# A change to a kernel

A Trainium2 kernel in raw Bass. Each change is traced through the code before it is run; then its result is given, and at the end why.

## The inputs

From the reference program:

~~~python
D_MODEL = 2048
BATCH = 1
SEQ = 256
DEPTH = 2
N_META = 16
N_A = DEPTH // 2
N_B = DEPTH - N_A
HG_KDIM = 128
HG_HEADS = D_MODEL // HG_KDIM
HG_FDIM = HG_HEADS * HG_KDIM
HG_VDIM = D_MODEL // HG_HEADS
CHUNK = 64
FOX_HEADS = 16
FOX_HDIM = D_MODEL // FOX_HEADS
Q_BLOCK = 128
EPS = 1e-6
MASK_VALUE = -1e30
DEPTH_2 = 1
HYENA_WIDTH = 1024
HYENA_ORDER = 2
HYENA_EMB = 33
HYENA_FILTER_HIDDEN = 64
HYENA_FAST_DECAY = 0.3
HYENA_SLOW_DECAY = 1.5
HYENA_TARGET = 1e-2
MLSTM_WIDTH = 1024
MLSTM_HEADS = 4
MLSTM_HEAD_DIM = MLSTM_WIDTH // MLSTM_HEADS
MLSTM_CHUNK = 128
N_MLSTM_GATES = 4 * MLSTM_HEADS
SHORT_CONV = 3
SHORT_CONV_CH = 3 * HYENA_WIDTH + 2 * MLSTM_WIDTH
IN_COLS = SHORT_CONV_CH + 2 * MLSTM_WIDTH + N_MLSTM_GATES + 2 * D_MODEL
FFN_HIDDEN = -(-8 * D_MODEL // (3 * 256)) * 256
RMS_EPS = 1e-6
_drawn_inputs = setup_inputs
def setup_inputs(seed=0):
    out = dict(first_inputs(seed))
    for name, value in second_inputs(seed + 1).items():
        if name != "x":
            out[name + "_2"] = value
    return out
def setup_inputs(seed=0):
    import zlib
    import numpy as np
    out = dict(_drawn_inputs(seed))
    spreads = {}
    factors = {'gamma_lb': 6.844,
     'a_norm': 3.129,
     'a_out_norm': 4.174,
     'kv_norm': 8.0,
     'fox_b_f': 4.451,
     'fox_k_norm': 8.0,
     'b_norm': 8.0,
     'b_q_norm': 8.0,
     'filt_freq1_2': 30.072,
     'filt_freq2_2': 30.968,
     'norm1_w_2': 8.0,
     'w_in_2': 3.483,
     'conv_w_2': 3.466,
     'conv_b_2': 64.0,
     'filt_w1_2': 3.624,
     'filt_b1_2': 4.386,
     'filt_w2_2': 3.616,
     'filt_b2_2': 8.0,
     'filt_w3_2': 3.584,
     'hyena_bias_2': 5.976,
     'mlstm_gate_bias_2': 64.0,
     'w_branch_a_2': 3.52,
     'w_branch_b_2': 64.0,
     'w_out_2': 3.473,
     'norm2_w_2': 64.0,
     'w_gate_up_2': 33.992,
     'w_down_2': 34.008}
    for name, (base, spread) in spreads.items():
        noise = np.random.default_rng([zlib.crc32(name.encode()), seed]).standard_normal(out[name].shape)
        drawn = base * np.exp(spread * noise) if base else spread * noise
        out[name] = jnp.asarray(drawn.astype(out[name].dtype))
    for name, factor in factors.items():
        out[name] = (out[name] * factor).astype(out[name].dtype)
    return out
~~~

## The kernel

This version passes the check below. Parts that the changes do not touch are left out, as marked.

~~~python
from contextlib import ExitStack
import numpy as np
import concourse.bass as bass
from concourse import mybir
F32 = mybir.dt.float32
F32R = mybir.dt.float32r
U32 = mybir.dt.uint32
ALU = mybir.AluOpType
ACT = mybir.ActivationFunctionType
X = mybir.AxisListType.X
P = 128
D = 2048
NT = D // P
META, SEQ = 16, 256
T = META + SEQ
HEADS = 16
HW = 1024
HT = HW // P
MH = 4
# ... lines 20 to 30 left out
for _name, _w in (("a_norm", NT), ("a_out_norm", NT), ("kv_norm", NT), ("k_norm", NT), ("b_norm", NT),
# ... lines 32 to 42 left out
class Product:
# ... lines 44 to 52 left out
    def first(self, gg, c):
        return self.c0 + gg * self.k_chunks + c
    def slot(self, gg, c):
        return self.first(gg, c) % RING
    def index(self, p, gg, c):
        return p * (2 * self.k_chunks) + self.first(gg, c)
    def landings(self, p, gg, c):
        return p * (2 * self.k_chunks // RING) + (self.first(gg, c) // RING + 1)
# ... lines 61 to 96 left out
        before = self.prologue + sum(a + b for a, b in self.fills[:i])
# ... lines 98 to 104 left out
def layout():
# ... lines 106 to 112 left out
    p["b_in"] = Columns(2 * HEADS, META, SEQ)
# ... lines 114 to 122 left out
def program(nc, stream, h_in, params, consts, masks_a, mask_fox, mask_ml, dft, windows, z_pos, w1, w2, w3, out):
# ... lines 124 to 126 left out
    pieces = {"a_in": 4, "a_out": 4, "kv": 4, "b_in": 4, "b_out": 4, "w2": 4, "branches": 4, "out2": 4,
              "gate_up": 4}
    piece0, x_split = {}, {}
    total = 0
    for name, n in pieces.items():
        piece0[name], total = total, total + n
        x_split[name] = total
    with ExitStack() as ctx:
        sems = {}
        def S(name):
            if name not in sems:
                sems[name] = ctx.enter_context(nc.semaphore(name))
            return sems[name]
        def sb(stack, name, shape, dt=F32):
            return stack.enter_context(nc.sbuf_tensor(name, shape, dt))
        raw = [sb(ctx, f"raw{i}", [P, CHUNK]) for i in range(RING)]
        hi = [sb(ctx, f"hi{i}", [P, CHUNK], F32R) for i in range(RING)]
        lo = [sb(ctx, f"lo{i}", [P, CHUNK], F32R) for i in range(RING)]
        H = sb(ctx, "H", [P, NT, T])
        par = sb(ctx, "par", [P, NPARAM])
        cst = sb(ctx, "cst", [P, 288])
        small = sb(ctx, "small", [P, 2, T])
        eps_t = sb(ctx, "eps_t", [P, 1])
        ident_r = sb(ctx, "ident_r", [P, HEADS], F32R)
        h2T = sb(ctx, "h2T", [FILT, SEQ])
        ident = cst[:, 0:128]
        ones = cst[:, 128:256]
# ... lines 154 to 159 stand in the diff
            return cst[0:rows, i:i + 1].to_broadcast([rows, P])
        with ExitStack() as ph:
            m_VT = sb(ph, "m_VT", [P, 2, HW])
            m_NM = [sb(ph, f"m_NM{s}", [P, 2, SEQ]) for s in range(2)]
            m_W = [sb(ph, f"m_W{s}", [P, 2, SEQ]) for s in range(2)]
            m_P = [sb(ph, f"m_P{s}", [P, 2, SEQ]) for s in range(2)]
            MR = sb(ph, "MR", [MH, 2, 6, SEQ])
        with ExitStack() as ph:
            y_win = sb(ph, "y_win", [P, 2, 2, 512])
            y_FB = sb(ph, "y_FB", [P, 2, 2, 512])
            y_SUM = sb(ph, "y_SUM", [P, 2, 512])
            y_K = sb(ph, "y_K", [P, 2, 2, 512])
            y_U = sb(ph, "y_U", [P, 2, 512])
        with ExitStack() as ph:
# ... lines 174 to 189 left out
            gam = sb(ph, "gam", [P, 7, NT])
            dec = sb(ph, "dec", [P, HEADS, 5])
        with ExitStack() as ph:
            BK = sb(ph, "BK", [P, NT, T])
            BV = sb(ph, "BV", [P, NT, T])
            BQ = sb(ph, "BQ", [P, NT, SEQ])
            BZ = sb(ph, "BZ", [P, NT, SEQ])
            fox_m = sb(ph, "fox_m", [P, 416])
            F_row = sb(ph, "F_row", [HEADS, 6, T])
            F_parts = sb(ph, "F_parts", [P, 2, 416], F32R)
            b_FQ = sb(ph, "b_FQ", [P, 2 * HEADS])
            b_gq = sb(ph, "b_gq", [P, NT])
            b_PT = [sb(ph, f"b_PT{s}", [P, 640]) for s in range(2)]
            b_st = sb(ph, "b_st", [P, 2, 3, 2])
# ... lines 204 to 214 stand in the diff
                with ExitStack() as late:
                    b_VT = [sb(late, f"b_VT{s}", [P, 384]) for s in range(2)]
                    b_L = [sb(late, f"b_L{s}", [P, 416]) for s in range(2)]
        with ExitStack() as ph:
            MG = sb(ph, "MG", [P, 2 * NT, SEQ])
            HY = sb(ph, "HY", [P, 3 * HT, SEQ])
            MO = sb(ph, "MO", [P, HT, SEQ])
            with ExitStack() as sub:
                MV = sb(sub, "MV", [P, HT, SEQ])
                QK = sb(sub, "QK", [P, 2 * HT, SEQ])
                ml_m = sb(sub, "ml_m", [P, 2, 2, SEQ])
                dftm = sb(sub, "dftm", [P, 4, 2, SEQ])
                m_C = sb(sub, "m_C", [P, 16])
            with ExitStack() as sub:
                w3_0 = sb(sub, "w3_0", [FILT, 4, 512])
                y_T = [sb(sub, f"y_T{s}", [P, 2, 512]) for s in range(2)]
                w3_1 = sb(sub, "w3_1", [FILT, 4, 512])
            w3_t = (w3_0, w3_1)
        with ExitStack() as ph:
            with ExitStack() as sub:
                g_scratch = sb(sub, "g_scratch", [P, NT, SEQ])
# ... lines 236 to 244 left out
        for name in ("a_in", "a_out", "kv", "b_in", "b_out", "w2", "out2", "gate_up"):
# ... lines 246 to 248 left out
        prod["b_in"].full_rms = True
# ... lines 250 to 259 left out
        def follow(eng, q, chunk, before, parts, mid=lambda: None, at=2, early={}):
            def group(p, gg, then):
                for c in range(q.k_chunks):
                    if then is before and c in early:
                        early[c]()
# ... lines 265 to 304 left out
        def _(gp):
            gp.dma_start(a_m[:, :, :], masks_a).then_inc(S("masks_a_landed"), 16)
            def fold_squares(i, scratch, n):
                for half in range(2):
                    gp.wait_ge(S("squares"), 4 * i + 2 * half + 2)
                    t = scratch[:, 8 * half:8 * half + 4, 0:n]
                    gp.tensor_tensor(t, t, scratch[:, 8 * half + 4:8 * half + 8, 0:n], ALU.add)\
                        .then_inc(S("squares_adding"), 1)
                gp.wait_ge(S("squares_adding"), 3 * (i - 1) + 2)
                t = scratch[:, 0:4, 0:n]
                gp.tensor_tensor(t, t, scratch[:, 8:12, 0:n], ALU.add).then_inc(S("squares_adding"), 1)
                gp.wait_ge(S("squares_adding"), 3 * (i - 1) + 3)
                t = scratch[:, 0:2, 0:n]
                gp.tensor_tensor(t, t, scratch[:, 2:4, 0:n], ALU.add).then_inc(S("squares_folded"), 1)
            for h in range(HEADS):
                gp.wait_ge(S("a_exp"), 4 * (h + 1))
                w = a_W[h % 2]
                gp.tensor_tensor(w[:, 2, :], AF[:, h, :], w[:, 2, :], ALU.mult).then_inc(S("a_state_in"), 1)
                gp.tensor_tensor(AB[:, h, :], AQ[:, h, :], AB[:, h, :], ALU.mult).then_inc(S("a_state_in"), 1)
            fold_squares(1, AB, T)
            gp.wait_ge(S("xl_ready"), x_split["kv"])
            gp.dma_start(fox_m[:, :], mask_fox).then_inc(S("mask_fox_landed"), 16)
            gp.wait_ge(S("xl_ready"), x_split["b_in"])
# ... lines 328 to 333 stand in the diff
            fold_squares(2, MG, SEQ)
            w3_halves = w3.rearrange("p (b h n) -> h p b n", h=2, n=512)
            gp.wait_ge(S("m_vt"), 4)
            gp.dma_start(w3_0[:, :, :], w3_halves[0]).then_inc(S("w3_landed0"), 16)
            gp.wait_ge(S("m_num"), 2 * MH)
            gp.dma_start(y_win[:, :, :, :], windows[:, :, :, 0:512]).then_inc(S("window_landed0"), 16)
            gp.wait_ge(S("m_out"), MH)
            gp.dma_start(w3_1[:, :, :], w3_halves[1]).then_inc(S("w3_landed1"), 16)
            gp.wait_ge(S("y_windowed"), 4 * 2)
            gp.dma_start(y_win[:, :, :, :], windows[:, :, :, 512:1024]).then_inc(S("window_landed1"), 16)
            fold_squares(3, g_scratch, SEQ)
        @block.scalar
        def _(act):
            n_self = [0]
            def own(ins, name=None, count=None):
                if name is None:
                    n_self[0] += 1
                name, count = name or "act_own", count or n_self[0]
                ins.then_inc(S(name), 1)
                act.wait_ge(S(name), count)
# ... lines 354 to 373 left out
            def squares(q, scratch, tok0, n):
                act.activation(scratch[:, 4 * q:4 * q + 4, 0:n], H[:, 4 * q:4 * q + 4, tok0:tok0 + n],
                               ACT.Square).then_inc(S("squares"), 1)
            def scaled_input(name, i, scratch, tok0, n):
# ... lines 378 to 382 left out
                if i[1] is not None:
                    for q in range(4):
                        act.wait_ge(S("xl_ready"), piece0[name] + q + 1)
                        squares(q, scratch, tok0, n)
            def rms(i, n):
                act.wait_ge(S("sum_ready"), i + 1)
                act.activation(small[:, 0, 0:n], PS[:, sum_bank[i], 0:n], ACT.Sqrt, bias=eps_t[:, :], scale=1.0 / D)\
# ... lines 390 to 408 left out
            def a_first_sums():
# ... lines 410 to 412 left out
                act.activation(gam[:, 3:5, :], gam[:, 1:3, :], ACT.Exp).then_inc(S("gam_exp"), 1)
            def first(do, after):
# ... lines 415 to 420 left out
            def with_log(p, gg):
                quarter = 2 * (p - 4) + gg
                act.wait_ge(S("a_forget"), 4 * quarter + 4)
                act.activation(AB[:, 4 * quarter:4 * quarter + 4, :], AF[:, 4 * quarter:4 * quarter + 4, :],
                               ACT.Ln).then_inc(S("a_log"), 1)
            tail = follow(act, q, chunk, lambda: None,
                          [(2, first(a_first_sums, through(q, AQ, 0, ACT.Silu, "a_act"))),
                           (2, through(q, AF, 2, ACT.Sigmoid, "a_act")), (2, with_log)], early=a_early)
            def a_exps(h):
                w = a_W[h % 2]
                act.wait_ge(S("a_diff"), 4 * (h + 1))
                own(act.activation(w[:, 1, :], w[:, 0, :], ACT.Exp, scale=-1.0), "a_exp", 4 * h + 1)
                act.activation(w[:, 0, :], w[:, 0, :], ACT.Exp).then_inc(S("a_exp"), 1)
                act.activation(w[:, 2, :], w[:, 2, :], ACT.Exp).then_inc(S("a_exp"), 1)
                act.activation(AB[:, h, :], AB[:, h, :], ACT.Exp).then_inc(S("a_exp"), 1)
            def a_out_copy(h):
                act.wait_ge(S("a_o"), h + 1)
                act.activation(AF[:, h, :], PS[:, 7, 0:T], ACT.Square).then_inc(S("a_oe"), 1)
# ... lines 439 to 445 left out
            def a_inverse(g):
                act.wait_ge(S("a_var"), 4 * g + 4)
                v = AF[:, 4 * g:4 * g + 4, :]
                own(act.activation(v, v, ACT.Ln, bias=eps_t[:, :], scale=1.0 / P))
                act.activation(v, v, ACT.Exp, scale=-0.5).then_inc(S("a_inv"), 1)
# ... lines 451 to 460 left out
            own(act.activation(dec[:, :, :], AB[:, :, 15::64], ACT.Exp), "a_decay", 1)
# ... lines 462 to 493 left out
                a_out_copy(HEADS - 1)
                a_silu(3)
                a_split(2)
            def a_end():
                a_variance(HEADS - 1)
                a_inverse(3)
            follow(act, prod["a_out"], chunk, lambda: None, [(2, nothing)],
                   early={3: a_last, 4: a_rest, 5: a_end, 6: lambda: a_split(3)})
            follow(act, prod["kv"], chunk, lambda: scaled_input("kv", (1, 1), AB, 0, T), [(4, nothing)],
                   lambda: rms(1, T))
            mini(prod["fl"])
            def b_mid():
                act.wait_ge(S("f_abs"), 1)
# ... lines 507 to 547 stand in the diff
            def b_split(g):
                act.wait_ge(S("b_y"), 4 * g + 4)
                act.activation(XH[:, 4 * g:4 * g + 4, 0:SEQ], BZ[:, 4 * g:4 * g + 4, :], ACT.Copy)\
                    .then_inc(S("xh_ready"), 1)
            def b_pt_copy(h):
                act.wait_ge(S("b_pt"), h + 1)
                if h >= 2:
                    act.wait_ge(S("b_o"), h - 1)
                act.activation(b_PT[h % 2][:, 0:384], PS[:, 6, 0:384], ACT.Copy).then_inc(S("b_pta"), 1)
# ... lines 557 to 562 stand in the diff
                act.wait_ge(S("b_vt"), i + 1)
                if i >= 2:
                    act.wait_ge(S("b_o"), i - 1)
                act.activation(b_VT[s][:, 0:256], PS[:, 5, 128:384], ACT.Copy).then_inc(S("b_v"), 1)
                act.activation(b_VT[s][0:16, 256:384], PS[0:16, 5, 0:128], ACT.Copy).then_inc(S("b_v"), 1)
                for k in B_PLAN.prepared[i][0]:
                    prep(z0 + k)
                if i >= 1:
                    b_pt_copy(i - 1)
                act.wait_ge(S("b_max"), 2 * (i + 1))
                act.activation(b_L[s][:, 0:144], b_L[s][:, 0:144], ACT.Exp, bias=b_st[:, s, 0, 0:1],
                               accum_out=b_st[:, s, 1, 0:1]).then_inc(S("b_exp"), 1)
                act.activation(b_L[s][:, 144:416], b_L[s][:, 144:416], ACT.Exp, bias=b_st[:, s, 0, 1:2],
                               accum_out=b_st[:, s, 1, 1:2]).then_inc(S("b_exp"), 1)
# ... lines 577 to 587 left out
            follow(act, prod["b_out"], chunk, lambda: None, [(2, nothing)],
                   early={3: b_last, 4: lambda: b_split(2), 6: lambda: b_split(3)})
# ... lines 590 to 598 left out
            def mixers():
                act.wait_ge(S("m_gates_scaled"), 1)
                for d in range(2):
                    for k in range(2):
                        r = 32 * (2 * d + k)
                        act.activation(MR[:, d, k, :], small[r:r + MH, 0, 0:SEQ], ACT.Identity,
                                             bias=pc("gate_b", 0, slice(r, r + MH))).then_inc(S("m_gates"), 1)
                act.wait_ge(S("m_abs"), 1)
                own(act.activation(MR[:, :, 3, :], MR[:, :, 2, :], ACT.Exp, scale=-1.0))
                act.activation(MR[:, :, 3, :], MR[:, :, 3, :], ACT.Ln, bias=ones[0:MH, 0:1]).then_inc(S("m_ln"), 1)
# ... lines 609 to 613 left out
                act.activation(MR[:, :, 1, :], MR[:, :, 3, :], ACT.Exp).then_inc(S("m_floor"), 1)
# ... lines 615 to 617 left out
                for n in range(2 * MH + 1):
                    if n < 2 * MH:
# ... lines 620 to 623 left out
                        for st in range(2):
                            k = 8 * d + 4 * st + h
                            act.activation(m_W[s][:, st, :], m_NM[s][:, st, :], ACT.Exp, bias=m_C[:, k:k + 1])\
# ... lines 627 to 653 left out
            follow(act, prod["br_b"], chunk, mixers, [(2, nothing)], at=3, early={2: tail_w2})
# ... lines 655 to 683 left out
        def _(dve):
            n_self = [0]
            def own(ins, name=None, count=None):
                if name is None:
                    n_self[0] += 1
                name, count = name or "dve_own", count or n_self[0]
                ins.then_inc(S(name), 1)
                dve.wait_ge(S(name), count)
# ... lines 692 to 696 left out
            def chunk(q, p, gg, c):
# ... lines 698 to 700 left out
                dve.tensor_tensor(lo[s][:, :], raw[s][:, :], hi[s][:, :].bitcast(F32), ALU.subtract)\
                    .then_inc(lo_ready, 1)
            def prep(k):
                dve.wait_ge(hi_ready, k + 1)
                dve.wait_ge(chunk_used, k + 1)
                dve.tensor_tensor(lo[k % RING][:, :], raw[k % RING][:, :], hi[k % RING][:, :].bitcast(F32),
                                  ALU.subtract).then_inc(lo_ready, 1)
# ... lines 708 to 720 left out
            def gained(k, gain, scratch, tok0, n):
                for t in range(4 * k, 4 * k + 4):
                    dve.tensor_scalar(scratch[:, t, 0:n], H[:, t, tok0:tok0 + n], pc(gain, t), None, ALU.mult)\
# ... lines 724 to 741 left out
            def lo_piece(name, k, src, n):
                dve.wait_ge(S("xh_ready"), piece0[name] + k + 1)
                dve.tensor_tensor(XL[:, 4 * k:4 * k + 4, 0:n], src, XH[:, 4 * k:4 * k + 4, 0:n].bitcast(F32),
                                  ALU.subtract).then_inc(S("xl_ready"), 1)
            def rms(i, n):
                dve.wait_ge(S("rms_ready"), i + 1)
                own(dve.reciprocal(small[:, 1, 0:n], small[:, 0, 0:n]))
# ... lines 749 to 752 left out
            dve.memset(eps_t[:, :], EPS).then_inc(S("eps_set"), 1)
            dve.wait_ge(S("params_landed"), 16)
            rows = slice(0, FILT)
            def filter_argument(layer):
                dve.wait_ge(S("f_mm"), layer + 1)
                own(dve.tensor_scalar(f_t[:, 0, :], PS[rows, 4, 0:SEQ], pc(f"filt_b{layer + 1}", 0, rows),
                                      pc(f"filt_f{layer + 1}", 0, rows), ALU.add, ALU.mult))
# ... lines 760 to 783 left out
            def a_first_sums():
# ... lines 785 to 787 left out
                dve.tensor_tensor(gam[:, 1, :], g0, gam[:, 0, :], ALU.subtract).then_inc(S("gam_diff"), 1)
                dve.tensor_tensor(gam[:, 2, :], g1, gam[:, 0, :], ALU.subtract).then_inc(S("gam_diff"), 1)
                dve.wait_ge(S("gam_exp"), 1)
                own(dve.tensor_tensor(gam[:, 0, :], gam[:, 3, :], gam[:, 4, :], ALU.add))
                own(dve.reciprocal(gam[:, 0, :], gam[:, 0, :]))
# ... lines 793 to 814 left out
            tail = follow(dve, q, chunk, lambda: None, [(2, with_sums), (2, scaled(q, AF, 2)), (2, forget)], early=a_early)
            def a_diffs(h):
# ... lines 817 to 822 left out
                dve.tensor_tensor(w[:, 0, META:].rearrange("p (c t) -> p c t", c=4), chunks, middle, ALU.subtract)\
                    .then_inc(S("a_diff"), 1)
                dve.tensor_copy(w[:, 0, 0:META], AB[:, h, 0:META]).then_inc(S("a_diff"), 1)
                dve.tensor_tensor(w[:, 2, META:].rearrange("p (c t) -> p c t", c=4), last, chunks, ALU.subtract)\
                    .then_inc(S("a_diff"), 1)
                dve.tensor_tensor(w[:, 2, 0:META], AB[:, h, META - 1:META].to_broadcast([P, META]), AB[:, h, 0:META],
                                  ALU.subtract).then_inc(S("a_diff"), 1)
# ... lines 830 to 874 left out
            def a_finish(g):
                dve.wait_ge(S("a_inv"), g + 1)
                for h in range(4 * g, 4 * g + 4):
                    own_last(dve.scalar_tensor_tensor(out=AQ[:, h, :], in0=AQ[:, h, :], scalar=pc("a_out_norm", h),
# ... lines 879 to 926 left out
            tail = follow(dve, prod["a_out"], chunk, lambda: None, [(2, residual(prod["a_out"], "kv_norm", AB, 0, T))],
                          early={3: a_last, 4: lambda: a_split(2), 5: a_end, 6: lambda: a_split(3)})
# ... lines 929 to 936 left out
            tail_kv = follow(dve, q, chunk, kv_input, [(2, scaled(q, BK, 0)), (2, scaled(q, BV, 2))], kv_mid)
            mini(prod["fl"])
            q = prod["b_in"]
            def b_input():
# ... lines 941 to 944 left out
                scaled_input("b_in", "b_norm", BN, META, SEQ, 0)
                own(dve.tensor_scalar(F_row[:, 0, :], F_row[:, 0, :], pc("b_f", 0, slice(0, HEADS)), None, ALU.add))
                dve.scalar_tensor_tensor(out=F_row[:, 1, :], in0=F_row[:, 0, :], scalar=-1.0, in1=F_row[:, 0, :],
                                         op0=ALU.mult, op1=ALU.max).then_inc(S("f_abs"), 1)
                dve.tensor_scalar(b_gq[:, :], par[:, COLS["q_norm"]:COLS["q_norm"] + NT], float(P) ** -0.5, None, ALU.mult)\
                    .then_inc(S("b_gq"), 1)
            q = prod["b_in"]
            def b_mid():
                dve.wait_ge(S("f_ln"), 1)
                own(dve.scalar_tensor_tensor(out=F_row[:, 4, :], in0=F_row[:, 0, :], scalar=0.0, in1=F_row[:, 3, :],
                                             op0=ALU.min, op1=ALU.subtract))
                own(dve.tensor_tensor_scan(F_row[:, 5, :], ones[0:HEADS, 0:1].to_broadcast([HEADS, T]), F_row[:, 4, :], 0.0,
                                           ALU.mult, ALU.add), "f_sum", 1)
                own(dve.tensor_scalar(F_row[:, 1, :], F_row[:, 5, :], -1.0, None, ALU.mult), "f_sum", 2)
                for a, b in ((0, 144), (144, 416)):
                    own(dve.tensor_copy(F_parts[0:HEADS, 0, a:b], F_row[:, 1, 0:b - a]))
                    dve.tensor_tensor(F_parts[0:HEADS, 1, a:b], F_row[:, 1, 0:b - a], F_parts[0:HEADS, 0, a:b].bitcast(F32),
                                      ALU.subtract).then_inc(S("f_parts"), 1)
                dve.tensor_copy(ident_r[:, :], ident[:, 0:HEADS]).then_inc(S("f_parts"), 1)
            rs_b = small[:, 1, META:T].unsqueeze(1).to_broadcast([P, 2, SEQ])
            def b_pair(dst, m, tile, name):
# ... lines 966 to 985 stand in the diff
                    dve.wait_ge(S("b_o"), h - 1)
                dve.tensor_copy(b_PT[h % 2][0:16, 384:640], PS[0:16, 7, 0:256]).then_inc(S("b_ptb"), 1)
            def b_logits(h):
                s = h % 2
                dve.wait_ge(S("b_s"), h + 1)
                if h == 0:
                    dve.wait_ge(S("mask_fox_landed"), 16)
                if h >= 2:
                    dve.wait_ge(S("b_pt"), h - 1)
                for i, (a, b) in enumerate(((0, 144), (144, 416))):
                    dve.scalar_tensor_tensor(out=b_L[s][:, a:b], in0=PS[:, 4, a:b],
                                             scalar=b_FQ[:, HEADS * i + h:HEADS * i + h + 1],
                                             in1=fox_m[:, a:b], op0=ALU.add, op1=ALU.add).then_inc(S("b_logit"), 1)
                dve.wait_ge(S("b_logit"), 2 * (h + 1))
                for i, (a, b) in enumerate(((0, 144), (144, 416))):
                    dve.tensor_reduce(b_st[:, s, 0, i:i + 1], b_L[s][:, a:b], X, ALU.max, negate=True)\
                        .then_inc(S("b_max"), 1)
            def b_probs(h):
                s = h % 2
                dve.wait_ge(S("b_exp"), 2 * (h + 1))
                own(dve.reciprocal(b_st[:, s, 2, :], b_st[:, s, 1, :]))
                for i, (a, b) in enumerate(((0, 144), (144, 416))):
                    dve.tensor_scalar(b_L[s][:, a:b], b_L[s][:, a:b], b_st[:, s, 2, i:i + 1], None, ALU.mult)\
                        .then_inc(S("b_p"), 1)
            def b_product(h):
                dve.wait_ge(S("b_o"), h + 1)
                dve.wait_ge(S("b_act"), h // 2 + 1)
                dve.tensor_tensor(BZ[:, h, :], PS[:, 7, SEQ:2 * SEQ], BZ[:, h, :], ALU.mult).then_inc(S("b_y"), 1)
            def b_split(g):
# ... lines 1015 to 1022 stand in the diff
                for s in range(2):
                    own_last(dve.memset(b_VT[s][:, 256:384], 0.0))
                own_wait()
                dve.sem_inc(S("b_cleared"), 1)
            prep(q.c0)
            prep(q.c0 + 1)
            b_input()
            prep(q.c0 + 2)
            prep(q.c0 + 3)
            for k in range(2 * HEADS):
                if k % 4 == 0 and k:
                    b_pair(BQ, k // 4 - 1, 0, "b_q")
                if k == 1:
                    b_clear()
                if k == 2:
# ... lines 1038 to 1061 stand in the diff
                    b_pt_copy(i - 1)
                b_logits(i)
                for k in B_PLAN.prepared[i][1]:
                    prep(z0 + k)
                b_probs(i)
                for m in B_PLAN.pairs_at(i):
                    if m < HEADS // 2 - 1:
                        b_pair(BZ, m, HEADS, "b_z")
                if 1 <= i < HEADS - 1:
                    b_product(i - 1)
            def b_last():
                b_pair(BZ, HEADS // 2 - 1, HEADS, "b_z")
                b_split(0)
                b_pt_copy(HEADS - 1)
# ... lines 1076 to 1080 left out
            tail_b = follow(dve, prod["b_out"], chunk, lambda: None,
                            [(2, residual(prod["b_out"], "norm1", MG, META, SEQ))],
                            early={3: b_last, 4: b_rest, 6: lambda: b_split(3)})
# ... lines 1084 to 1121 left out
            def mlstm():
# ... lines 1123 to 1130 left out
                own(dve.scalar_tensor_tensor(out=MR[:, :, 1, :], in0=MR[:, :, 1, :], scalar=0.0, in1=MR[:, :, 3, :],
                                             op0=ALU.min, op1=ALU.subtract))
                one = ones[0:MH, 0:1].to_broadcast([MH, SEQ])
# ... lines 1134 to 1137 left out
                own(dve.tensor_tensor(MR[:, :, 0, :], MR[:, :, 0, :], MR[:, :, 2, :], ALU.subtract), "m_cr", 1)
# ... lines 1139 to 1141 left out
                own(dve.tensor_tensor(MR[:, :, 3, :], MR[:, :, 5, :], MR[:, :, 2, :], ALU.subtract))
# ... lines 1143 to 1168 left out
                dve.reciprocal(MR[:, :, 2, :], MR[:, :, 0, :]).then_inc(S("m_rden"), 1)
# ... lines 1170 to 1182 left out
            def hyena():
                def windowed(u):
# ... lines 1185 to 1195 left out
                    dve.tensor_tensor(y_FB[:, 0, :, :], y_FB[:, 0, :, :], y_FB[:, 1, :, :], ALU.subtract)\
                        .then_inc(S("y_sums"), 1)
                def spectra_product(u):
# ... lines 1199 to 1203 left out
                    for part in range(n_parts):
# ... lines 1205 to 1212 left out
                        own(dve.tensor_tensor(t0, t0, t1, ALU.subtract), "y_spectrum", 2 * (u + part) + 1)
# ... lines 1214 to 1218 left out
                def gated(u):
                    half, o = u // 2, u % 2
                    dve.wait_ge(S("y_inv"), u + 1)
                    for j in range(4):
                        t = 4 * half + j
                        own_last(dve.scalar_tensor_tensor(out=HY[:, t, :], in0=HY[:, t, :],
                                                          scalar=pc("hyena_bias", HT * o + t),
# ... lines 1226 to 1264 left out
            tail_b = follow(dve, prod["br_b"], chunk, mixers, [(2, branch(prod["br_b"], False))], at=3,
                            early={2: tail_w2})
# ... lines 1267 to 1277 left out
            def gate_up(p, gg):
# ... lines 1279 to 1281 left out
                else:
# ... lines 1283 to 1287 left out
                    dve.tensor_tensor(GL[:, bass.ds(p * 4, 4), :], g_p[:, :, :],
                                      GH[:, bass.ds(p * 4, 4), :].bitcast(F32), ALU.subtract).then_inc(S("gl_ready"), 1)
# ... lines 1290 to 1299 left out
        def _(pe):
            def passes(bank, n, w_hi, w_lo, x_hi, x_lo, start, stop):
                pe.matmul(PS[:, bank, 0:n], w_hi, x_hi, start=start, stop=False)
                pe.matmul(PS[:, bank, 0:n], w_hi, x_lo, start=False, stop=False)
                return pe.matmul(PS[:, bank, 0:n], w_lo, x_hi, start=False, stop=stop)
            def product(q, xh=XH, xl=XL, between={}, pieces=None):
                def pair(p, first):
                    for gg in range(2):
                        pe.wait_ge(bank_free[gg], p + (q.use0[gg] + 1))
                        for c in range(q.k_chunks):
                            s = q.slot(gg, c)
                            pe.wait_ge(lo_ready, q.index(p, gg, c) + (RING + 1))
                            for kk in range(2):
                                k = 2 * c + kk
                                x = q.x_tile + k
                                if first and gg == 0 and k % pieces[2] == 0:
# ... lines 1316 to 1322 left out
                            if first and gg == 0 and c in between:
                                between[c]()
                if pieces is None:
                    pieces = ("xl_ready", q.x_ready, 4)
# ... lines 1327 to 1340 left out
            def columns(q, chunk, bank, col0, kks=range(8), pieces=None):
# ... lines 1342 to 1346 left out
                for kk in kks:
                    k = 8 * c + kk
                    if pieces is not None and k % 4 == 0:
                        pe.wait_ge(S("xl_ready"), pieces + k // 4 + 1)
                    col = slice(128 * kk, 128 * kk + 128)
                    dst = PS[:, bank, col0:col0 + q.tokens]
# ... lines 1353 to 1358 left out
            def squares_sum_first():
                pe.wait_ge(S("consts_landed"), 16)
                pe.wait_ge(S("squares_summed"), 3)
                for k in range(4):
                    ins = pe.matmul(PS[:, sum_bank[0], 0:T], ones, AV[:, k, :], start=k == 0, stop=k == 3)
                ins.then_inc(S("sum_ready"), 1)
            def squares_sum(i, scratch, n):
# ... lines 1366 to 1370 left out
                for k in range(tiles_left):
# ... lines 1372 to 1375 left out
                    ins = pe.matmul(PS[:, sum_bank[i], 0:n], ones, scratch[:, k, 0:n], start=k == 0,
# ... lines 1377 to 1383 left out
            def filter_layer_1():
                pe.wait_ge(S("mlp_landed"), 48)
                pe.wait_ge(bank_free[1], prod["b_in"].use0[1] + 1)
# ... lines 1387 to 1439 left out
            def a_norms(h):
# ... lines 1441 to 1443 left out
                pe.matmul(PS[:, 5, 0:T], ones, AF[:, h, :], start=True, stop=True).then_inc(S("a_osum"), 1)
            def a_gate_units(first, n):
                for u in range(first, first + n):
# ... lines 1447 to 1451 left out
                return first + n
# ... lines 1453 to 1460 left out
                if i >= 1:
                    a_states(i - 1)
                if i >= 2:
                    a_norms(i - 2)
                done = a_gate_units(done, A_PLAN.fills[i][1])
            a_outputs(HEADS - 2)
            a_states(HEADS - 1)
            def a_next_last():
                a_norms(HEADS - 2)
                a_outputs(HEADS - 1)
            pe.wait_ge(S("a_zout"), HEADS)
            product(prod["a_out"], between={0: a_next_last, 1: lambda: a_norms(HEADS - 1)})
            product(prod["kv"], between={5: lambda: squares_sum(1, AB, T)})
            mini(prod["fl"])
# ... lines 1475 to 1507 stand in the diff
                for blk, (a, b, _) in enumerate(blocks):
                    ins = pe.transpose(PS[0:b - a, 5, 128 * blk:128 * blk + 128], BV[:, h, a:b], ident)
                ins.then_inc(S("b_vt"), 1)
            def b_scores(h):
# ... lines 1512 to 1517 stand in the diff
                for k in range(2):
                    pe.matmul(PS[:, 4, 0:416], pick_r(h), F_parts[:, k, :], start=k == 0, stop=False)
                for i, (a, b) in enumerate(((0, 144), (144, 416))):
                    ins = pe.matmul(PS[:, 4, a:b], BQ[:, h, 128 * i:128 * i + 128], BK[:, h, 0:b - a], start=False,
                                    stop=i == 1)
                ins.then_inc(S("b_s"), 1)
            def b_turn(h):
                L = b_L[h % 2]
                pe.wait_ge(S("b_p"), 2 * (h + 1))
                if h >= 1:
                    pe.wait_ge(S("b_pta"), h)
                    pe.wait_ge(S("b_ptb"), h)
                pe.transpose(PS[0:16, 7, 0:128], L[:, 0:16], ident)
                pe.transpose(PS[0:16, 7, 128:256], L[:, 144:160], ident)
                pe.transpose(PS[:, 6, 256:384], L[:, 288:416], ident)
                pe.transpose(PS[:, 6, 0:128], L[:, 16:144], ident)
                pe.transpose(PS[:, 6, 128:256], L[:, 160:288], ident).then_inc(S("b_pt"), 1)
            def b_outputs(h):
                vt, pt = b_VT[h % 2], b_PT[h % 2]
                pe.wait_ge(S("b_pta"), h + 1)
                pe.wait_ge(S("b_ptb"), h + 1)
                pe.wait_ge(S("b_v"), 2 * (h + 1))
                if h >= 1:
                    pe.wait_ge(S("b_y"), h)
                pe.matmul(PS[:, 7, SEQ:2 * SEQ], vt[:, 256:384], pt[:, 384:640], start=True, stop=False)
                pe.matmul(PS[:, 7, SEQ:2 * SEQ], vt[:, 0:128], pt[:, 0:256], start=False, stop=False)
                pe.matmul(PS[:, 7, SEQ + 128:2 * SEQ], vt[:, 128:256], pt[:, 256:384], start=False, stop=True)\
                    .then_inc(S("b_o"), 1)
            def b_query_bank(chunk):
                m = chunk // 4
                if chunk == 0:
                    pe.wait_ge(bank_free[0], q.use0[0] + 1)
                elif chunk % 4 == 0 and m >= 2:
                    pe.wait_ge(S("b_q"), m - 1)
                return 2 + m % 2, SEQ * (chunk // 2 % 2)
            def b_gate_units(first, n):
                for u in range(first, first + n):
                    chunk = u // 2
                    m = chunk // 4
                    if u % 8 == 0:
                        if m < 2:
                            pe.wait_ge(S("b_q"), HEADS // 2 - 1 + m)
                        else:
                            pe.wait_ge(S("b_z"), m - 1)
                    columns(q, 2 * HEADS + chunk, 2 + m % 2, SEQ * (chunk // 2 % 2), range(4 * (u % 2), 4 * (u % 2) + 4))
# ... lines 1563 to 1581 stand in the diff
                ins = pe.transpose(PS[:, 4, HEADS * i:HEADS * i + HEADS], F_row[:, 5, a:b], ident[0:HEADS, 0:HEADS])
# ... lines 1583 to 1589 stand in the diff
                if i >= 1:
                    b_turn(i - 1)
                done = b_gate_units(done, B_PLAN.fills[i][1])
                if i >= 1:
                    b_outputs(i - 1)
            b_turn(HEADS - 1)
            pe.wait_ge(S("b_z"), HEADS // 2)
            product(prod["b_out"], between={1: lambda: b_outputs(HEADS - 1)})
            product(prod["w2"], between={5: lambda: squares_sum(2, MG, SEQ)})
            mini(prod["gates"])
            for gg in range(2):
                pe.wait_ge(bank_free[gg], prod["br_b"].use0[gg] + (1 if gg else 0))
            for b in range(4):
                for k in range(4):
# ... lines 1604 to 1635 left out
            for n in range(2 * MH):
# ... lines 1637 to 1643 left out
                for st in range(2):
                    pe.matmul(PS[0:16, 6 + d, 0:SEQ], one_hot(h), w[:, st, :], start=h == 0 and st == 0,
# ... lines 1646 to 1656 left out
            def y_spectrum(bank, m, src):
                for f in range(2):
                    for k in range(2):
                        ins = pe.matmul(PS[:, bank + f, :], dftm[:, m, k, 128 * f:128 * f + 128], src[:, k, :],
# ... lines 1661 to 1781 left out
def lay_out(v):
# ... lines 1783 to 1798 left out
    for name, key in (("a_norm", "a_norm"), ("a_out_norm", "a_out_norm"), ("kv_norm", "kv_norm"), ("k_norm", "fox_k_norm"),
# ... lines 1800 to 1823 left out
~~~

## The check

Each version is built for the chip and then run in the instruction-level simulator with its race detector on. The run must end, and the outputs must be finite and agree with the reference within bounds. A version can fail by a data race, a semaphore race, a deadlock, NaN or inf, wrong values, a read of memory that it has not written, or a refusal by the build. The simulator fills memory that was never written with NaN and refuses most reads of bytes that still belong to an earlier tile. The race detector takes semaphore waits and drains, with what follows from them, as order. Queue order serves between TensorE's matmuls and transposes, except in the row-tile case below; on another engine it does not order a compute instruction's write after an earlier compute instruction's read, whatever the distance. It also counts as data races, when nothing orders them, two engines on one PSUM bank and 32-partition quadrant, reads included; two matmuls from different row tiles of one tiling mode into one bank and quadrant; and two Pool instructions in which different Q7 cores both read or both write the same 16 partitions, the cores being counted from each operand's start partition. A wait on an engine's compute instruction covers its earlier compute instructions. Most reads of SBUF or PSUM bytes last written under another tensor's name are refused, padding included.

## Change 1, to the kernel above

~~~diff
--- before.py
+++ after.py
@@ -154,6 +154,11 @@
         PS = ctx.enter_context(nc.psum_tensor("PS", [P, 8, 512], F32))
         def pc(name, i, rows=slice(0, P)):
             return par[rows, COLS[name] + i:COLS[name] + i + 1]
+        def b_roots(batch, n):
+            t = b_N[:, :, :].rearrange("p h t -> p (h t)") if batch % 2 else BZ[:, :, :].rearrange("p h t -> p (h t)")
+            return t[:, 0:8 * n].rearrange("p (h t) -> p h t", h=8)
+        def b_squared(n):
+            return (BK, n, T) if n < HEADS else (BQ, n - HEADS, SEQ)
         def one_hot(i):
             return cst[:, 256 + 15 - i:256 + 31 - i]
         def pick(i, rows):
@@ -204,11 +209,9 @@
             with ExitStack() as sub:
                 BN = sb(sub, "BN", [P, NT, T])
             with ExitStack() as sub:
-                b_R = sb(sub, "b_R", [P, 2, T + SEQ], F32R)
-                b_rms = sb(sub, "b_rms", [HEADS, 2, T + SEQ])
+                b_N = sb(sub, "b_N", [P, 8, T])
                 with ExitStack() as early:
                     b_KS = [sb(early, f"b_KS{s}", [P, T]) for s in range(2)]
-                    b_QS = [sb(early, f"b_QS{s}", [P, 2, SEQ]) for s in range(2)]
                     zp = sb(early, "zp", [EMB, SEQ])
                     f_w = sb(early, "f_w", [FILT, 2, FILT])
                     f_t = sb(early, "f_t", [FILT, 2, SEQ])
@@ -328,6 +331,13 @@
             gp.dma_start(zp[:, :], z_pos).then_inc(S("mlp_landed"), 16)
             gp.dma_start(f_w[0:EMB, 0, :], w1).then_inc(S("mlp_landed"), 16)
             gp.dma_start(f_w[:, 1, :], w2).then_inc(S("mlp_landed"), 16)
+            for n in range(2 * HEADS):
+                x, h, w = b_squared(n)
+                if n >= HEADS and n % 2 == 0:
+                    gp.wait_ge(S("b_q"), h // 2 + 1)
+                if n >= 2:
+                    gp.wait_ge(S("b_sum"), n - 1)
+                gp.tensor_tensor(b_KS[n % 2][:, 0:w], x[:, h, :], x[:, h, :], ALU.mult).then_inc(S("b_sq"), 1)
             gp.wait_ge(S("xl_ready"), x_split["w2"])
             gp.dma_start(ml_m[:, :, :, :], mask_ml).then_inc(S("mask_ml_landed"), 16)
             gp.dma_start(dftm[:, :, :, :], dft).then_inc(S("dft_landed"), 16)
@@ -507,41 +517,33 @@
                 own(act.activation(F_row[:, 2, :], F_row[:, 1, :], ACT.Exp, scale=-1.0))
                 act.activation(F_row[:, 3, :], F_row[:, 2, :], ACT.Ln, bias=ones[0:HEADS, 0:1]).then_inc(S("f_ln"), 1)
             q = prod["b_in"]
-            def b_key_square(h):
-                if h == 0:
-                    act.wait_ge(S("xl_ready"), x_split["b_in"])
-                if h >= 2:
-                    act.wait_ge(S("b_ksum"), h - 1)
-                act.activation(b_KS[h % 2][:, :], BK[:, h, :], ACT.Square).then_inc(S("b_ksq"), 1)
-            def b_query_squares(m):
-                act.wait_ge(S("b_q"), m + 1)
-                if m >= 2:
-                    act.wait_ge(S("b_qsum"), m - 1)
-                act.activation(b_QS[m % 2][:, :, :], BQ[:, 2 * m:2 * m + 2, :], ACT.Square).then_inc(S("b_qsq"), 1)
-            def b_root(bank, sums, a, b):
-                act.wait_ge(S(sums[0]), sums[1])
-                act.activation(b_rms[:, 0, a:b], PS[0:HEADS, bank, 0:b - a], ACT.Sqrt, bias=eps_t[0:HEADS, :],
-                               scale=1.0 / P).then_inc(S("b_rms"), 1)
+            def b_log(n):
+                act.wait_ge(S("b_sum"), n + 1)
+                if n == HEADS:
+                    act.wait_ge(S("b_kn"), 8)
+                if n == HEADS + 8:
+                    act.wait_ge(S("b_kn"), HEADS)
+                w = b_squared(n)[2]
+                ins = act.activation(b_roots(n // 8, w)[:, n % 8, :], PS[:, n % 2, 0:w], ACT.Ln, bias=eps_t[:, :],
+                                     scale=1.0 / P)
+                ins.then_inc(S("b_log"), 1)
+                if n % 8 == 7:
+                    act.wait_ge(S("b_log"), n + 1)
+                    t = b_roots(n // 8, w)
+                    act.activation(t, t, ACT.Exp, scale=-0.5).then_inc(S("b_root"), 1)
             prep(q.c0)
             prep(q.c0 + 1)
             scaled_input("b_in", (2, None), BN, META, SEQ)
             prep(q.c0 + 2)
             prep(q.c0 + 3)
             for k in range(2 * HEADS):
-                m, c = k // 4, k % 4
-                if k < HEADS:
-                    b_key_square(k)
                 if k == 2:
                     b_mid()
                 if k in (8, 14):
                     filter_sine(k // 14)
-                if c == 1 and m >= 1:
-                    b_query_squares(m - 1)
-                if k == HEADS:
-                    b_root(0, ("b_ksum", HEADS), 0, T)
+                if 1 <= k < 2 * HEADS - 1:
+                    b_log(k - 1)
                 prep(q.c0 + k + 4)
-            b_query_squares(HEADS // 2 - 1)
-            b_root(1, ("b_qsum", HEADS // 2), T, T + SEQ)
             def b_gate(m):
                 act.wait_ge(S("b_z"), m + 1)
                 act.activation(BZ[:, 2 * m:2 * m + 2, :], BZ[:, 2 * m:2 * m + 2, :], ACT.Silu).then_inc(S("b_act"), 1)
@@ -557,6 +559,8 @@
             z0 = q.c0 + 2 * HEADS
             for k in B_PLAN.first_preps:
                 prep(z0 + k)
+            b_log(2 * HEADS - 2)
+            b_log(2 * HEADS - 1)
             act.wait_ge(S("b_cleared"), 1)
             for i in range(HEADS):
                 s = i % 2
@@ -966,20 +970,16 @@
                 dve.wait_ge(chunk_used, q.done(tile + 2 * m + 1))
                 dve.tensor_tensor(dst[:, 2 * m:2 * m + 2, :], PS[:, 2 + m % 2, :].rearrange("p (a t) -> p a t", a=2), rs_b,
                                   ALU.mult).then_inc(S(name), 1)
-            def b_inverse(count, a, b):
-                dve.wait_ge(S("b_rms"), count)
-                own(dve.reciprocal(b_rms[:, 1, a:b], b_rms[:, 0, a:b]))
-                own(dve.tensor_copy(b_R[0:HEADS, 0, a:b], b_rms[:, 1, a:b]))
-                dve.tensor_tensor(b_R[0:HEADS, 1, a:b], b_rms[:, 1, a:b], b_R[0:HEADS, 0, a:b].bitcast(F32), ALU.subtract)\
-                    .then_inc(S("b_rrms"), 1)
             def b_key_norm(h):
-                dve.wait_ge(S("b_kspread"), h + 1)
-                dve.scalar_tensor_tensor(out=BK[:, h, :], in0=BK[:, h, :], scalar=pc("k_norm", h), in1=PS[:, 0, 0:T],
-                                         op0=ALU.mult, op1=ALU.mult).then_inc(S("b_kn"), 1)
+                dve.wait_ge(S("b_root"), h // 8 + 1)
+                dve.scalar_tensor_tensor(out=BK[:, h, :], in0=BK[:, h, :], scalar=pc("k_norm", h),
+                                         in1=b_roots(h // 8, T)[:, h % 8, :], op0=ALU.mult, op1=ALU.mult)\
+                    .then_inc(S("b_kn"), 1)
             def b_query_norm(h):
-                dve.wait_ge(S("b_qspread"), h + 1)
-                dve.scalar_tensor_tensor(out=BQ[:, h, :], in0=BQ[:, h, :], scalar=b_gq[:, h:h + 1], in1=PS[:, 1, 0:SEQ],
-                                         op0=ALU.mult, op1=ALU.mult).then_inc(S("b_qn"), 1)
+                dve.wait_ge(S("b_root"), h // 8 + 3)
+                dve.scalar_tensor_tensor(out=BQ[:, h, :], in0=BQ[:, h, :], scalar=b_gq[:, h:h + 1],
+                                         in1=b_roots(h // 8 + 2, SEQ)[:, h % 8, :], op0=ALU.mult, op1=ALU.mult)\
+                    .then_inc(S("b_qn"), 1)
             def b_pt_copy(h):
                 dve.wait_ge(S("b_pt"), h + 1)
                 if h >= 2:
@@ -1015,8 +1015,7 @@
                 lo_piece("b_out", g, BZ[:, 4 * g:4 * g + 4, :], SEQ)
             def b_clear():
                 dve.wait_ge(S("xl_ready"), x_split["b_in"])
-                for t in (F_parts, b_R):
-                    own(dve.memset(t[:, :, :].bitcast(F32), 0.0))
+                own(dve.memset(F_parts[:, :, :].bitcast(F32), 0.0))
                 for s in range(2):
                     own(dve.memset(b_PT[s][:, 384:640], 0.0))
             def b_clear_late():
@@ -1038,24 +1037,23 @@
                     b_mid()
                 if k in (8, 14):
                     filter_argument(k // 14)
-                if k == HEADS + 1:
-                    b_inverse(1, 0, T)
-                if k >= HEADS + 2:
-                    b_key_norm(k - HEADS - 2)
+                for first, norm in ((10, b_key_norm), (HEADS + 2, b_key_norm), (HEADS + 10, b_query_norm)):
+                    if first <= k < first + 4:
+                        h = 2 * (k - first) + (8 if first == HEADS + 2 else 0)
+                        norm(h)
+                        norm(h + 1)
                 prep(q.c0 + k + 4)
             b_pair(BQ, HEADS // 2 - 1, 0, "b_q")
-            for h in (HEADS - 2, HEADS - 1):
-                b_key_norm(h)
             dve.wait_ge(S("f_t"), 1)
             dve.tensor_copy(b_FQ[:, :], PS[:, 4, 0:2 * HEADS]).then_inc(S("f_q"), 1)
             dve.wait_ge(S("f_q"), 1)
-            b_inverse(2, T, T + SEQ)
             b_clear_late()
             z0 = q.c0 + 2 * HEADS
             for k in B_PLAN.first_preps:
                 prep(z0 + k)
             for i in range(HEADS):
-                b_query_norm(i)
+                if i >= 8:
+                    b_query_norm(i)
                 for k in B_PLAN.prepared[i][0]:
                     prep(z0 + k)
                 if i >= 1:
@@ -1475,33 +1473,12 @@
             q = prod["b_in"]
             def pick_r(h):
                 return ident_r[:, h:h + 1].to_broadcast([P, P])
-            def b_key_sum(h):
-                pe.wait_ge(S("b_ksq"), h + 1)
-                pe.matmul(PS[0:HEADS, 0, 0:T], one_hot(h), b_KS[h % 2][:, :], start=h == 0, stop=h == HEADS - 1)\
-                    .then_inc(S("b_ksum"), 1)
-            def b_query_sums(m):
-                pe.wait_ge(S("b_qsq"), m + 1)
-                for j in range(2):
-                    h = 2 * m + j
-                    ins = pe.matmul(PS[0:HEADS, 1, 0:SEQ], one_hot(h), b_QS[m % 2][:, j, :], start=h == 0, stop=h == HEADS - 1)
-                ins.then_inc(S("b_qsum"), 1)
-            def b_key_spread(h):
-                if h == 0:
-                    pe.wait_ge(S("b_rrms"), 1)
-                    pe.wait_ge(S("f_parts"), 3)
-                else:
-                    pe.wait_ge(S("b_kn"), h)
-                for k in range(2):
-                    ins = pe.matmul(PS[:, 0, 0:T], pick_r(h), b_R[:, k, 0:T], start=k == 0, stop=k == 1)
-                ins.then_inc(S("b_kspread"), 1)
-            def b_query_spread(h):
-                if h == 0:
-                    pe.wait_ge(S("b_rrms"), 2)
-                else:
-                    pe.wait_ge(S("b_qn"), h)
-                for k in range(2):
-                    ins = pe.matmul(PS[:, 1, 0:SEQ], pick_r(h), b_R[:, k, T:T + SEQ], start=k == 0, stop=k == 1)
-                ins.then_inc(S("b_qspread"), 1)
+            def b_sum(n):
+                w = b_squared(n)[2]
+                pe.wait_ge(S("b_sq"), n + 1)
+                if n >= 2:
+                    pe.wait_ge(S("b_log"), n - 1)
+                pe.matmul(PS[:, n % 2, 0:w], ones, b_KS[n % 2][:, 0:w], start=True, stop=True).then_inc(S("b_sum"), 1)
             def b_values(h):
                 if h >= 1:
                     pe.wait_ge(S("b_v"), 2 * h)
@@ -1512,6 +1489,7 @@
                 pe.wait_ge(S("b_qn"), h + 1)
                 pe.wait_ge(S("b_kn"), h + 1)
                 if h == 0:
+                    pe.wait_ge(S("f_parts"), 3)
                     pe.wait_ge(S("f_q"), 1)
                 else:
                     pe.wait_ge(S("b_logit"), 2 * h)
@@ -1563,19 +1541,15 @@
                 return first + n
             for k in range(2 * HEADS):
                 columns(q, k, *b_query_bank(k), pieces=q.x_ready if k < 2 else None)
-                if k < HEADS:
-                    b_key_sum(k)
+                if k < 2 * HEADS - 2:
+                    b_sum(k)
                 if k == 5:
                     filter_layer_1()
                 if k == 11:
                     filter_layer_2()
-                if k % 4 == 2 and k >= 4:
-                    b_query_sums(k // 4 - 1)
-                if k >= HEADS + 1:
-                    b_key_spread(k - HEADS - 1)
             done = b_gate_units(0, 2)
-            b_key_spread(HEADS - 1)
-            b_query_sums(HEADS // 2 - 1)
+            b_sum(2 * HEADS - 2)
+            b_sum(2 * HEADS - 1)
             pe.wait_ge(bank_free[1], q.use0[1] + 1)
             pe.wait_ge(S("f_sum"), 1)
             for i, (a, b) in enumerate(((16, 144), (144, 272))):
@@ -1583,7 +1557,6 @@
             ins.then_inc(S("f_t"), 1)
             done = b_gate_units(done, B_PLAN.prologue - done)
             for i in range(HEADS):
-                b_query_spread(i)
                 b_values(i)
                 done = b_gate_units(done, B_PLAN.fills[i][0])
                 b_scores(i)
~~~

### Trace

1. The hunks in order.
 - Helpers: `b_roots` (even batches in BZ, odd in `b_N`) and `b_squared` (BK for n<16, then BQ).
 - Allocation: `b_N` [P,8,T] replaces `b_R` and `b_rms`; `b_QS` leaves the `early` scope.
 - Pool: 32 squares into `b_KS[n%2]`, semaphore `b_sq`.
 - Scalar: `b_log` (Ln from PS bank n%2, Exp per batch of 8) replaces squares and roots; logs 30 and 31 follow the first preps.
 - Vector: norms read SBUF roots, in pairs at k=10..13, 18..21, 26..29, and i>=8; `b_inverse` and the `b_R` memset go.
 - Tensor: `b_sum(n)` with `ones` into banks 0/1; spreads go; `f_parts` moves to `b_scores(0)`.

2. Does Pool read BK before it is written? The removed `b_key_square(0)` waited on `x_split["b_in"]`. Pool's stream has `gp.wait_ge(S("xl_ready"), x_split["b_in"])` before the MLP loads and the new loop. That count comes from Vector after its BK writes, so it covers them. For BQ, n=16 waits `b_q`>=1 and n=30 waits `b_q`>=8; odd n shares the pair. Both operands are the same SBUF slice starting at partition 0, so each core stays in its own partitions, and no PSUM is touched.

3. The two-slot ring. Pool n=2 waits `b_sum`>=1 (matmul 0 finished); n=31 waits 30 (matmul 29 finished). Tensor n waits `b_sq`>=n+1. Bank reuse: `b_sum(2)` waits `b_log`>=1, `b_sum(31)` waits 30, so Ln 29 has left bank 1. Ln n waits `b_sum`>=n+1. Scalar reading one bank while Tensor writes the other is no collision. Width is 272 for n<16 and 256 after, the same for writer and readers. Each matmul has start and stop, so nothing accumulates across heads. Bank ownership at the start comes from `bank_free[0]` in `b_query_bank(0)`, ahead of `b_sum(0)`.

4. Is there a cycle?
 - k=0..3: Scalar does log 0 at k=1, then `b_mid`, then log 1 at k=2. `b_sum(3)` needs two logs, which need only `b_sum(0)` and `b_sum(1)`.
 - k=8: Scalar's sine precedes log 7 and needs Vector's k=8 argument, which needs `filter_layer_1` at Tensor k=5. `b_sum(9)` needs log 7; nothing goes back.
 - Vector k=10 wants `b_root`>=1, the Exp after log 7 at Scalar k=8. Vector k=18 wants 2 (Scalar k=16). Scalar k=17 performs log 16 after `b_kn`>=8, from Vector k=10..13. Scalar k=25 wants `b_kn`>=16, from Vector k=21.
 - Tensor k=28: `b_sum(28)` needs `b_q`>=7, written at Vector k=28 from chunks 24..27, already consumed. The norms at Vector k=26 and 27 need only `b_root`>=3 from Scalar k=24.

5. The tail. The loop does logs 0..29, giving `b_log`=30. `b_sum(30)` needs 29 and `b_sum(31)` needs exactly 30, so Tensor does not wait for the two late logs. Gate units before them need `b_q`>=7 and chunk 32, prepared at k=28. `b_q`=8 is produced after Vector's loop and before its `f_t` wait. Tensor then signals `f_t` and runs the prologue, so preps that need used chunks can advance. Logs 30 and 31 follow, `b_root` becomes 4, and Vector needs it only at i=8. No cycle appears.

6. Root storage reuse. Batch 0 in BZ is overwritten from log 16, after `b_kn`>=8 covers its readers. Batch 1 in `b_N` is overwritten from log 24, after `b_kn`>=16. The in-place Exp follows a wait for its own last Ln. Flat extents are 2176 of BZ's 4096 elements and all 2176 of `b_N`, so they fit and each read element is written under its name.

7. Can the later `b_pair(BZ, 0)` overwrite batch 2 roots while Vector still reads them? Queue order alone would not order that write after the reads. Between them stand `dve.tensor_copy(b_FQ...)` incrementing `f_q` and `dve.wait_ge(S("f_q"), 1)`; that wait covers the earlier query norms 0..7.

8. Removing `b_QS` moves the overlay. In floats per partition: `b_KS` 0..544, `zp` 544..800, `f_w` 800..928 (FILT taken as 64), `f_t` 928..1440. Late: `b_VT` 0..768, `b_L0` 768..1184, `b_L1` 1184..1600. Formerly `f_t` lay beyond all of these; now `b_L` falls on it. Is that ordered? Tensor's reads of `f_w`, `f_t` and `b_KS` precede its `f_t`-semaphore instruction, on which Vector waits before `b_clear_late` and the logits. Scalar's last sine is at k=14; Vector's `b_root`>=2 wait at k=18 covers it. Vector's own accesses are covered by `f_q`. `b_L` is fully written, and `b_VT` columns 256..384 are cleared under their own name, so no stale-name read follows.

9. `b_N`, `b_KS` and `zp` also lie over BN. Their first writes follow the `b_in` count, directly or through `b_sq` and `b_sum`, when BN has been consumed. Space falls: 8704 + 6400 bytes against 8448 + 9856 before, and below BN's 17408.

10. In-place norms. Vector writes BK[h] only after `b_root`, which follows Pool's read through sum and log. BQ's same-engine read after `b_pair` is ordered by the chain `b_q`, Pool, Tensor, Scalar, `b_root`. `b_qn` rises 1..8 early, then one per i; `b_scores(h)` needs h+1. The `f_parts`>=3 wait is kept at h=0, and F_parts is still cleared. Before `b_out` reuses banks 0/1, `b_scores(8)` waits `b_qn`>=9, after `b_root`=4, so all logs have read.

11. Values: a matmul by `ones` puts the head's sum of squares on every partition; Ln with scale 1/P and bias eps, then Exp at -0.5, gives 1/sqrt(mean+eps), the same form as `a_inverse`. The query gain keeps its P**-0.5. The matmul is plain fp32, so no split is needed.

12. No fault is found. The riskiest new access is the logits' write to `b_L` over the old `f_t`, closed by the `f_t` and `b_root` waits; next is BZ as scratch, closed by `f_q`. Hidden prep lines leave a small remainder. The forecast is a pass.

Verdict before the run: it passes the check (chance of passing: 86 in 100).

### Result

The version failed with a data race.

~~~text
PsumBankConflict: PSUM bank conflict (core 0): PE WRITE(PS) and the earlier DVE READ(PS) both use PSUM bank 7, partitions 0-31, and nothing orders them: the earlier instruction is DVE instruction #768 and engine PE is only synchronized with DVE instructions through #767.
Prior Instruction I-4836 : DVE TensorTensor wait:S[b_act]>=1 out=[dt.float32@BZ_set:[[4096, 128], [1, 256]]] in=[dt.float32@PS_set+3840:[[4096, 128], [1, 256]], dt.float32@BZ_set:[[4096, 128], [1, 256]]] op=AluOpType.mult  update:S[b_y]++1
Current Instruction I-12452 :  PE Matmult wait:S[b_ptb]>=1 out=[dt.float32@PS_set+3584:[[4096, 16], [1, 128]]] in=[dt.float32@cst_set:[[288, 128], [1, 128]], dt.float32@b_L1_set:[[416, 128], [1, 16]]] start_tensor_calc=True stop_tensor_calc=True is_transpose=True tile_size=(128, 32) tile_position=(0, 0) 
~~~

## Trying a fix

The message pairs `b_product(0)` on Vector (`b_act`>=1, reading bank 7 from column 256) with the first transpose of `b_turn(1)` on Tensor (`b_ptb`>=1, `b_L1`, bank 7 from column 0). `b_turn(1)` follows `b_scores(2)`, whose `b_qn`>=3 formerly waited for `b_query_norm(2)`, issued after `b_product(0)`. The change issues norms 0..7 before the head loop, in the hunk that adds `if i >= 8:`, so turns 1..6 lose that order; `b_pt_copy(0)` precedes the product, and so does `b_probs(1)`. `b_turn(h)` needs `b_y`>=h. Head 15 must be capped at 14: `b_last` runs `b_pt_copy(15)`, which waits on `b_turn(15)`, and product 14 is likely behind it. Placing the wait in `b_turn` keeps the early norms. `b_outputs` has its own `b_y` wait; banks 4, 5 and 6 have theirs.

~~~diff
--- before.py
+++ after.py
@@ -1504,4 +1504,5 @@
                 pe.wait_ge(S("b_p"), 2 * (h + 1))
                 if h >= 1:
+                    pe.wait_ge(S("b_y"), min(h, HEADS - 2))
                     pe.wait_ge(S("b_pta"), h)
                     pe.wait_ge(S("b_ptb"), h)
~~~

Product h-1 raises `b_y` to h, so each turn through 14 now follows that bank 7 read. Product h-1 needs `b_outputs(h-1)`, already issued, and the old `b_qn` wait demanded the same progress earlier in Tensor's order, so no cycle should arise. Turn 15 asks only for 14, which `b_outputs(14)` already awaited. No space changes. The remaining risk is another order in the hidden lines that the moved norms used to supply. Chance of passing: 88 in 100.

The patched version passed the check.

The run confirms that waiting on `b_y` removes the conflict and brings no deadlock or second fault; the patched version was not run on a chip. The patch cures the fault and keeps the early norms. For turns 7 to 15 the new wait asks for nothing that an earlier wait had not already supplied; only turns 1 to 6 can gain order, and whether waits in the left-out lines already covered some of these is not shown. The cap at 14 rests partly on the left-out place of `b_product(14)`, as the try's "likely" says; no run tested `h` uncapped.

## Why change 1 failed

The Trainium skill's PSUM page keys collisions to bank and 32-partition quadrant, not to address, so disjoint columns of bank 7 do not separate the two accesses.

In the passing kernel the cover was indirect: a wait on `b_qn`, made for the norm's operands, also carried the previous trip's product, because Vector issued that norm after it. From head 8 on, `b_scores` still gives that cover to the turns in the loop.

The results of a run on the chip could be harmed: the PSUM page measures this pairing as `PSUM_COLLISION` with wrong reads, if the two overlap in time.

The trace in hindsight. Step 10 held the deciding count, "`b_qn` rises 1..8 early, then one per i; `b_scores(h)` needs h+1", but applied it only to the norms' operands and to banks 0/1. It did not ask what else `b_qn` guarded. No step visited bank 7: `b_turn`, `b_outputs` and `b_product` are unchanged, and the trace followed changed buffers.

Setting Vector's trip i=1 beside Tensor's i=2 and asking which Tensor wait, in `b_turn(1)` or before it, implies the end of `b_product(0)` would have shown the gap. Step 12's "No fault is found" fell with this, and its list of riskiest accesses named the wrong places.

To carry over. When a change moves a semaphore's increments earlier on an in-order engine, list every instruction that used to precede them and no longer does, and check which unchanged accesses behind the waits relied on that: in PSUM by bank and quadrant, in SBUF by bytes.
